# A change to a kernel

A Trainium2 kernel in raw Bass. Each change is traced through the code before it is run; then its result is given, and at the end why.

## The reference

~~~python
import jax, jax.numpy as jnp
from jax import lax
import numpy as np
D_MODEL = 1024
BATCH = 1
SEQ = 512
DEPTH = 2
CHUNK = 128
SGU_GROUPS = 8
SGU_WIDTH = D_MODEL
SGU_GROUP_DIM = SGU_WIDTH // SGU_GROUPS
SB_HEADS = 8
SB_HEAD_DIM = 128
SB_WIDTH = SB_HEADS * SB_HEAD_DIM
Q_BLOCK = 128
D_FF = 4 * D_MODEL
CONV_WIDTH = 3
N_MOD = 6
EPS = 1e-6
IN_COLS = 2 * SGU_WIDTH + 3 * SB_WIDTH + 2 * D_MODEL
kernel_name = "hybrid_sgu_stickbreaking_convffn_trunk"
def _rmsnorm(x, g):
    xf = x.astype(jnp.float32)
    y = xf * lax.rsqrt(jnp.mean(xf * xf, axis=-1, keepdims=True) + EPS)
    return (y * g.astype(jnp.float32)).astype(x.dtype)
def _layernorm(x, g):
    xf = x.astype(jnp.float32)
    mu = jnp.mean(xf, axis=-1, keepdims=True)
    var = jnp.mean(jnp.square(xf - mu), axis=-1, keepdims=True)
    return ((xf - mu) * lax.rsqrt(var + EPS) * g.astype(jnp.float32)).astype(x.dtype)
def _modulate(h, shift, scale):
    return h * (1.0 + scale[:, None, :]) + shift[:, None, :]
def _chunked_sgu(u, v, g_sgu, w_spatial, b_spatial):
    b, s, _ = v.shape
    vn = _layernorm(v, g_sgu)
    vc = vn.reshape(b, s // CHUNK, CHUNK, SGU_GROUPS, SGU_GROUP_DIM)
    causal = jnp.tril(jnp.ones((CHUNK, CHUNK), dtype=bool))
    w_masked = jnp.where(causal[None], w_spatial, 0.0).astype(v.dtype)
    f = jnp.einsum('gts,bcsgd->bctgd', w_masked, vc)
    f = f + jnp.transpose(b_spatial, (1, 0)).astype(v.dtype)[None, None, :, :, None]
    return u * f.reshape(b, s, SGU_WIDTH)
def _stick_breaking_attention(q, k, v):
    b, h, s, dh = q.shape
    nb = s // Q_BLOCK
    scale = SB_HEAD_DIM ** -0.5
    qf = q.astype(jnp.float32) * scale
    kf = k.astype(jnp.float32)
    vf = v.astype(jnp.float32)
    outs = []
    for i in range(nb):
        kv_len = (i + 1) * Q_BLOCK
        qb = qf[:, :, i * Q_BLOCK:kv_len]
        z = jnp.einsum('bhqd,bhkd->bhqk', qb, kf[:, :, :kv_len])
        q_pos = i * Q_BLOCK + jnp.arange(Q_BLOCK)
        mask = jnp.arange(kv_len)[None, :] < q_pos[:, None]
        log_1m_beta = jnp.where(mask, jax.nn.log_sigmoid(-z), 0.0)
        suffix = lax.cumsum(log_1m_beta, axis=3, reverse=True)
        attn = jnp.exp(jnp.where(mask, z + suffix, -jnp.inf))
        outs.append(jnp.einsum('bhqk,bhkd->bhqd', attn, vf[:, :, :kv_len]))
    out = jnp.concatenate(outs, axis=2)
    out = jnp.transpose(out, (0, 2, 1, 3)).reshape(b, s, h * dh)
    return out.astype(v.dtype)
def _token_mixer(h, w_in, g_sgu, w_spatial, b_spatial, w_a_out, w_b_out, w_o):
    b, s, _ = h.shape
    proj = h @ w_in
    split_at = np.cumsum([SGU_WIDTH, SGU_WIDTH, SB_WIDTH, SB_WIDTH, SB_WIDTH, D_MODEL])
    u_a, v_a, q_b, k_b, v_b, gate_a, gate_b = jnp.split(proj, split_at, axis=-1)
    y_a = _chunked_sgu(jax.nn.gelu(u_a, approximate=False), jax.nn.gelu(v_a, approximate=False),
                       g_sgu, w_spatial, b_spatial) @ w_a_out
    to_heads = lambda t: jnp.transpose(t.reshape(b, s, SB_HEADS, SB_HEAD_DIM), (0, 2, 1, 3))
    y_b = _stick_breaking_attention(to_heads(q_b), to_heads(k_b), to_heads(v_b)) @ w_b_out
    merged = jax.nn.sigmoid(gate_a) * y_a + jax.nn.sigmoid(gate_b) * y_b
    return merged @ w_o
def _conv_ffn(h, w_up, conv_w, conv_b, w_down):
    s = h.shape[1]
    up = h @ w_up
    up_p = jnp.pad(up, ((0, 0), (CONV_WIDTH - 1, 0), (0, 0)))
    conv = conv_b[None, None, :]
    for kk in range(CONV_WIDTH):
        conv = conv + conv_w[kk][None, None, :] * up_p[:, kk:kk + s, :]
    a, bval = jnp.split(conv, 2, axis=-1)
    return (jax.nn.gelu(a, approximate=True) * bval) @ w_down
def setup_inputs(seed: int = 0) -> dict:
    key = jax.random.key(seed)
    ks = jax.random.split(key, 20)
    L, D = DEPTH, D_MODEL
    nrm = lambda k, shape, sc: jax.random.normal(k, shape, jnp.float32) * sc
    return {
        "x": nrm(ks[0], (BATCH, SEQ, D), 1.0),
        "c": nrm(ks[1], (BATCH, D), 1.0),
        "w_ada": nrm(ks[2], (L, D, N_MOD * D), 0.1 * D ** -0.5),
        "b_ada": nrm(ks[3], (L, N_MOD * D), 0.05),
        "g_pre_mix": 1.0 + nrm(ks[4], (L, D), 0.05),
        "g_post_mix": 1.0 + nrm(ks[5], (L, D), 0.05),
        "g_pre_ffn": 1.0 + nrm(ks[6], (L, D), 0.05),
        "g_post_ffn": 1.0 + nrm(ks[7], (L, D), 0.05),
        "w_in": nrm(ks[8], (L, D, IN_COLS), D ** -0.5),
        "g_sgu": 1.0 + nrm(ks[9], (L, SGU_WIDTH), 0.05),
        "w_spatial": nrm(ks[10], (L, SGU_GROUPS, CHUNK, CHUNK), CHUNK ** -0.5),
        "b_spatial": 1.0 + nrm(ks[11], (L, SGU_GROUPS, CHUNK), 0.1),
        "w_a_out": nrm(ks[12], (L, SGU_WIDTH, D), SGU_WIDTH ** -0.5),
        "w_b_out": nrm(ks[13], (L, SB_WIDTH, D), SB_WIDTH ** -0.5),
        "w_o": nrm(ks[14], (L, D, D), D ** -0.5),
        "w_up": nrm(ks[15], (L, D, 2 * D_FF), D ** -0.5),
        "conv_w": nrm(ks[16], (L, CONV_WIDTH, 2 * D_FF), CONV_WIDTH ** -0.5),
        "conv_b": nrm(ks[17], (L, 2 * D_FF), 0.02),
        "w_down": nrm(ks[18], (L, D_FF, D), D_FF ** -0.5),
    }
def reference(x, c, w_ada, b_ada, g_pre_mix, g_post_mix, g_pre_ffn, g_post_ffn,
              w_in, g_sgu, w_spatial, b_spatial, w_a_out, w_b_out, w_o,
              w_up, conv_w, conv_b, w_down):
    c_act = jax.nn.silu(c)
    for l in range(DEPTH):
        mod = c_act @ w_ada[l] + b_ada[l]
        shift_m, scale_m, gate_m, shift_f, scale_f, gate_f = jnp.split(mod, N_MOD, axis=-1)
        h = _modulate(_rmsnorm(x, g_pre_mix[l]), shift_m, scale_m)
        y = _token_mixer(h, w_in[l], g_sgu[l], w_spatial[l], b_spatial[l],
                         w_a_out[l], w_b_out[l], w_o[l])
        x = x + (1.0 + gate_m)[:, None, :] * _rmsnorm(y, g_post_mix[l])
        h = _modulate(_rmsnorm(x, g_pre_ffn[l]), shift_f, scale_f)
        y = _conv_ffn(h, w_up[l], conv_w[l], conv_b[l], w_down[l])
        x = x + (1.0 + gate_f)[:, None, :] * _rmsnorm(y, g_post_ffn[l])
    return x
_drawn_inputs = setup_inputs
def setup_inputs(seed=0):
    import zlib
    import numpy as np
    out = dict(_drawn_inputs(seed))
    spreads = {}
    factors = {}
    for name, (base, spread) in spreads.items():
        noise = np.random.default_rng([zlib.crc32(name.encode()), seed]).standard_normal(out[name].shape)
        drawn = base * np.exp(spread * noise) if base else spread * noise
        out[name] = __import__('jax').numpy.asarray(drawn.astype(out[name].dtype))
    for name, factor in factors.items():
        out[name] = (out[name] * factor).astype(out[name].dtype)
    return out
~~~

## The kernel

This version passes the check below. Parts that the changes do not touch are left out, as marked.

~~~python
from contextlib import ExitStack
import concourse.bass as bass
from concourse import mybir
F32 = mybir.dt.float32
F32R = mybir.dt.float32r
BF16 = mybir.dt.bfloat16
ALU = mybir.AluOpType
ACT = mybir.ActivationFunctionType
P = 128
D = 1024
S = 512
DEPTH = 2
KT = D // P
NC = S // P
HEADS = 8
DFF = 4 * D
QUARTERS = 4
PAIRS = DFF // P
SCALE = float(P) ** -0.5
EPS = 1e-6
HALF = S // 2
U_V = 0
U_U = U_V + KT
U_HEAD = U_U + KT
U_GA = U_HEAD + 4 * HEADS
U_GB = U_GA + KT
U_O = U_GB + 2 * KT
U_FFN = U_O + KT
UPQ = PAIRS // QUARTERS
FQ = 2 * UPQ + KT
# ... lines 31 to 36 stand in the diff
        return k, slice(0, S)
    return 4 + k % 4, half(0 if k < 8 else 1)
C_BADA = 0
# ... lines 40 to 44 left out
C_CB = 88
# ... lines 46 to 49 left out
ADA_FIRST = 16
ADA_IN = MODS - ADA_FIRST
ADA_USES = ADA_IN + 1 + ADA_FIRST
def half(hf):
    return slice(hf * HALF, (hf + 1) * HALF)
def n_keys(j):
    return S - P * j
def build(nc, xT, cvec, w_stream, w_ada, cols_d, w_sp, b_sp, outT):
    with ExitStack() as ctx:
        def sb(name, shape, dt=F32):
            return ctx.enter_context(nc.sbuf_tensor(name, shape, dt))
        def sem(name):
            return ctx.enter_context(nc.semaphore(name))
        X = sb("X", [P, KT, S])
        HH, HL = sb("HH", [P, KT, S], F32R), sb("HL", [P, KT, S], F32R)
        AH, AL = sb("AH", [P, KT, S], F32R), sb("AL", [P, KT, S], F32R)
        OH, OL = sb("OH", [P, KT, S], F32R), sb("OL", [P, KT, S], F32R)
        M = sb("M", [P, KT, S])
        raw = sb("raw", [P, RAW, D])
        WH, WL = sb("WH", [P, RING, KT, P], F32R), sb("WL", [P, RING, KT, P], F32R)
        SC = sb("SC", [P, 14 * S], F32R)
        T = sb("T", [P, 5, S])
        ada = sb("ada", [P, D])
        cact = sb("cact", [P, D])
        cols = sb("cols", [P, DEPTH * COLS])
        mod = sb("mod", [P, DEPTH * MODS])
        acc = sb("acc", [P, ADA_FIRST])
        coef = sb("coef", [P, 3, KT])
# ... lines 78 to 84 stand in the diff
        mv = sb("mv", [P, NC, 2])
        rstd = sb("rstd", [P, NC])
        off = {j: sum(n_keys(i) for i in range(j)) for j in range(NC)}
        SPH = {j: SC[:, off[j]:off[j] + n_keys(j)] for j in range(NC)}
        SPL = {j: SC[:, 1280 + off[j]:1280 + off[j] + n_keys(j)] for j in range(NC)}
        ATH = {j: SPH[0] if j == 0 else SC[:, 2560 + off[j] - S:2560 + off[j] - S + n_keys(j)] for j in range(NC)}
# ... lines 91 to 95 left out
        Y_BANKS, X_BANKS = (6, 5), (7, 6)
        GA_BANKS = (0, 1, 2, 4)
        GB_BANKS = (5, 6, 7, 3)
        ps = [ctx.enter_context(nc.psum_tensor(f"ps{i}", [P, S], F32)) for i in range(8)]
        w_landed = [sem(f"w_landed{i}") for i in range(RAW)]
        w_hi, w_split, unit_done = sem("w_hi"), sem("w_split"), sem("unit_done")
        half_done = sem("half_done")
        x_landed, cols_landed, c_landed = sem("x_landed"), sem("cols_landed"), sem("c_landed")
        ada_landed, ada_used, ada_first = sem("ada_landed"), sem("ada_used"), sem("ada_first")
        ada0_landed = [sem(f"ada0_landed{i}") for i in range(3)]
        c_ready = sem("c_ready")
# ... lines 107 to 114 stand in the diff
        q_evac, k_evac, vb_evac, ao_evac = sem("q_evac"), sem("k_evac"), sem("vb_evac"), sem("ao_evac")
        q_split, k_split, vb_tr, vb_split = sem("q_split"), sem("k_split"), sem("vb_tr"), sem("vb_split")
        z_done, ln1p, sp_ready, sfx = sem("z_done"), sem("ln1p"), sem("sp_ready"), sem("sfx")
        arg_masked, attn32, attn_ready = sem("arg_masked"), sem("attn32"), sem("attn_ready")
# ... lines 119 to 127 stand in the diff
        def next_layer(l, size, k):
            return nc.s_assert_within(l * size + k + size, size, DEPTH * size - 1,
                                      skip_runtime_bounds_check_because="only where l + 1 is a layer")
        def col(l, c):
# ... lines 132 to 144 stand in the diff
                for s in range(RAW):
                    sp.wait_ge(w_split, i * RAW + (s + 1))
                    sp.dma_start(raw[:, s], w_stream[bass.ds(i * RAW + (s + RAW), 1)].rearrange("o p n -> (o p) n")
                                 ).then_inc(w_landed[s], 16)
            sp.wait_ge(x_new, (DEPTH * 2 + 1) * 2 * KT)
            sp.dma_start(outT, X[:, :, :]).then_inc(out_landed, 16)
            sp.wait_ge(out_landed, 16)
        @block.gpsimd
        def _(pool):
            nc.gpsimd.memset(ones[:, :], 1.0).then_inc(pool_consts, 1)
# ... lines 155 to 161 stand in the diff
                    pool.wait_ge(w_hi, i * RING + (s + 1))
                    nc.gpsimd.tensor_tensor(WL[:, s].rearrange("p k n -> p (k n)"), raw[:, s % RAW],
                                            WH[:, s].rearrange("p k n -> p (k n)").bitcast(F32),
                                            ALU.subtract).then_inc(w_split, 1)
        @block.scalar
        def _(act):
            def split(l, i, n):
                act.wait_ge(w_landed[n % RAW], (l * (UNITS // RAW) + i * (RING // RAW) + (n // RAW + 1)) * 16)
                act.wait_ge(unit_done, l * UNITS + i * RING + (n + 1))
                nc.scalar.activation(WH[:, n % RING].rearrange("p k n -> p (k n)"), raw[:, n % RAW],
                                     ACT.Copy).then_inc(w_hi, 1)
            def ahead(l, i, base, s):
                split(l, i, base + s + RING)
            def ready(l, i, base, s):
                act.wait_ge(unit_done, l * UNITS + i * 4 + (base + s + 1 + RING))
            def load_ada(l, j):
                act.wait_ge(ada_used, l * ADA_USES + j + 2)
                act.dma_start(ada[:, :], w_ada[bass.ds(l * MODS + (j + ADA_FIRST), 1)].rearrange("o p n -> (o p) n")
                              ).then_inc(ada_landed, 16)
            def square(n, hf, ms):
# ... lines 182 to 215 stand in the diff
                x_root(2 * l, 1)
                shifted(2 * l, 1)
                act.wait_ge(ada_used, l * ADA_USES + 1)
                act.dma_start(ada[:, :], b_sp[bass.ds(l, 1)].to_broadcast([P, D])).then_inc(bsp_landed, 16)
# ... lines 220 to 246 left out
                def head(h, first):
                    base = U_HEAD
# ... lines 249 to 304 left out
                with act.Fori(0, KT // 2) as i:
                    for s in range(4):
                        if s % 2 == 0:
                            ready(l, i, U_GB, s)
                            act.wait_ge(merged, l * KT + i * 2 + (s // 2 + 1))
                            nc.scalar.activation(T[:, s], ps[GB_BANKS[s]][:, :], ACT.Sigmoid).then_inc(gb_sig, 1)
                        ahead(l, i, U_GB, s)
                        load_ada(l, i * 4 + (2 * HEADS + s))
                nc.scalar.preload_act_table(ACT.Sqrt)
                act.wait_ge(merged, l * KT + (KT + 2))
# ... lines 315 to 338 stand in the diff
                def tap(l, q, i, s):
                    tile = q * UPQ + i * 2 + (s // 2 + PAIRS * (s % 2))
                    act.wait_ge(g_ready, (l * QUARTERS + q) * UPQ + i * 2 + (s // 2 + 1))
                    nc.scalar.activation(T[:, s], ps[s][:, :], ACT.Identity, scale=col(l, tile + (C_CW + 4 * PAIRS)),
                                         bias=col(l, tile + C_CB)).then_inc(tap2, 1)
                def quarter(q, last):
                    with act.Fori(0, UPQ // 2) as i:
                        for s in range(4):
# ... lines 347 to 356 left out
                            if s % 2:
                                act.wait_ge(conved, ((l * QUARTERS + q) * UPQ + i * 2) * 2 + (s + 4))
                                nc.scalar.activation(T[:, s - 1], T[:, s - 1], ACT.Gelu_apprx_tanh
                                                     ).then_inc(gelued, 1)
                    if not last:
                        for i in range(KT // 4):
                            for s in range(4):
                                ahead(l, q * (FQ // 4) + (2 * UPQ // 4 + i), U_FFN, s)
# ... lines 365 to 372 stand in the diff
                    quarter(q, False)
# ... lines 374 to 388 stand in the diff
                dve.wait_ge(unit_done, l * UNITS + i * 4 + (base + s + 1 + RING))
            def hi_lo(hi, lo, src, done):
                nc.vector.tensor_copy(hi, src)
                dve.drain()
                return nc.vector.tensor_tensor(lo, src, hi.bitcast(F32), ALU.subtract).then_inc(done, 1)
            def ada_unit(l, j):
                dve.wait_ge(ada_landed, l * MODS * 16 + (j + 1) * 16)
                nc.vector.tensor_tensor_reduce(out=ada[:, :], in0=ada[:, :], in1=cact[:, :], scale=1.0, scalar=0.0,
                                               op0=ALU.mult, op1=ALU.add, accum_out=acc[:, 0:1]).then_inc(ada_used, 1)
                dve.drain()
                nc.vector.tensor_tensor(mod[:, bass.ds(l * MODS + j + ADA_FIRST, 1)], acc[:, 0:1],
                                        col(l, j + (C_BADA + ADA_FIRST)), ALU.add)
                dve.drain()
            def modulation(sh, sc, g):
                nc.vector.tensor_copy(coef[:, 2], mod[:, bass.ds(sh, KT)])
# ... lines 404 to 414 stand in the diff
                    nc.vector.scalar_tensor_tensor(out=HL[:, m, t], in0=M[:, m, t],
# ... lines 416 to 423 stand in the diff
                    if m:
                        low(m - 1)
                low(KT - 1)
                dve.drain()
            def post_coef(l, which):
                gate, g = (GATE_F, C_GPOSTF) if which else (GATE_M, C_GPOSTM)
# ... lines 430 to 437 stand in the diff
                dve.drain()
                for m in ms:
# ... lines 440 to 455 stand in the diff
                                               accum_out=acc[:, k:k + 1]).then_inc(ada_first, 1)
            dve.drain()
# ... lines 458 to 463 stand in the diff
            dve.sem_inc(a_ready, 4)
            dve.sem_inc(q_split, 1)
            dve.sem_inc(k_split, 1)
            dve.sem_inc(o_split, 1)
# ... lines 468 to 488 stand in the diff
                with dve.Fori(0, KT // 4) as i:
                    for s in range(4):
# ... lines 491 to 499 left out
                for c in range(NC):
                    ins = nc.vector.bn_aggr(mv[:, c], stats[:, c])
# ... lines 502 to 509 left out
                for c in range(NC):
                    src = M_tok[:, c].rearrange("p (g d) -> p g d", g=KT)
                    nc.vector.tensor_copy(AH[:, :, c * P:(c + 1) * P], src)
                dve.drain()
                for c in range(NC):
                    src = M_tok[:, c].rearrange("p (g d) -> p g d", g=KT)
# ... lines 516 to 520 left out
                with dve.Fori(0, KT // 4) as i:
                    for s in range(4):
# ... lines 523 to 526 left out
                        bias = ada[:, bass.ds(g * P, P)].unsqueeze(1).to_broadcast([P, NC, P])
# ... lines 528 to 586 left out
                with dve.Fori(0, KT // 2) as i:
                    for s in (1, 3):
# ... lines 589 to 597 left out
                              AL[:, bass.ds(g, 1)].rearrange("p o t -> p (o t)"), T[:, s - 1], merged)
                        ada_unit(l, i * 4 + (2 * HEADS + s - 1))
# ... lines 600 to 628 stand in the diff
                    with dve.Fori(0, UPQ // 2) as i:
                        for s in range(4):
                            tile = q * UPQ + i * 2 + (s // 2 + PAIRS * (s % 2))
                            dve.wait_ge(tap2, ((l * QUARTERS + q) * UPQ + i * 2) * 2 + (s + 1))
# ... lines 633 to 659 left out
                    if not last:
                        for m in range(KT):
                            n = q * (FQ // 4) + (2 * UPQ // 4 + m // 4)
                            ready(l, n, U_FFN, m % 4)
                            nc.vector.tensor_tensor(M[:, m], M[:, m], ps[4 + m % 2][:, :], ALU.add
                                                    ).then_inc(dn_added, 1)
                        dve.drain()
# ... lines 667 to 735 stand in the diff
                    pe.wait_ge(v_gelu, l * KT + i * 4 + (s + 1))
                    pe.wait_ge(v_copied, l * KT + i * 4 + (s + 1))
                    for c in range(NC):
# ... lines 739 to 755 stand in the diff
                def spatial(g):
                    if g >= 2:
                        pe.wait_ge(a_ready, l * KT + g - 1 + 4)
                    for c in range(NC):
                        last = mm3(ps[4 + g % 2][:, c * P:(c + 1) * P], AH[:, g, c * P:(c + 1) * P],
                                   AL[:, g, c * P:(c + 1) * P], WSH[:, g * P:(g + 1) * P],
                                   WSL[:, g * P:(g + 1) * P], True, True)
                    last.then_inc(f_done, 1)
# ... lines 764 to 773 left out
                def suffix(h, js):
                    for j in js:
                        pe.wait_ge(sp_ready, l * 32 + h * 4 + (NC - j))
                        for k in range(j, NC):
                            at = (k - j) * P
                            for part in (SPH[k], SPL[k]):
                                last = nc.tensor.matmul(ps[4 + j][:, at:n_keys(j)],
# ... lines 781 to 783 left out
                def values(h):
                    pe.wait_ge(o_split, l * HEADS + h + 1)
                    pe.wait_ge(vb_split, l * HEADS + h + 1 + 1)
                    for j in (3, 2, 1, 0):
                        pe.wait_ge(attn_ready, l * 32 + h * 4 + (NC - j))
                        out = ps[3][:, j * P:S]
                        vh, vl = VH[:, j * P:(j + 1) * P], VL[:, j * P:(j + 1) * P]
                        nc.tensor.matmul(out, vh, ATH[j], start=j == NC - 1, stop=False, skip_group_check=True)
                        nc.tensor.matmul(out, vh, ATL[j], start=False, stop=False, skip_group_check=True)
                        last = nc.tensor.matmul(out, vl, ATH[j], start=False, stop=j == 0, skip_group_check=True)
                    last.then_inc(av_done, 1)
# ... lines 795 to 800 left out
                def head(h, first):
# ... lines 802 to 823 left out
                    for c in range(NC):
                        last = nc.tensor.transpose(ps[2][:, c * P:(c + 1) * P], T[:, 2, c * P:(c + 1) * P],
# ... lines 826 to 832 left out
                for u in range(KT):
# ... lines 834 to 842 left out
                    if u == 2:
                        values(HEADS - 1)
                pe.wait_ge(o_split, l * HEADS + HEADS + 1)
                pe.sem_inc(pe_stage, 1)
                with pe.Fori(0, KT // 2) as i:
# ... lines 848 to 895 stand in the diff
    from concourse.bass_utils import run_bass_kernel_spmd as run
    a = {k: np.asarray(v) for k, v in inputs.items()}
    L = DEPTH
    def units(w):
# ... lines 900 to 904 left out
    a_out, b_out, w_o, up = flat(a["w_a_out"]), flat(a["w_b_out"]), flat(a["w_o"]), flat(a["w_up"])
    pair = lambda *w: np.stack(w, axis=2).reshape(L, -1, P, KT * P)
    up = pair(up[:, :PAIRS], up[:, PAIRS:])
# ... lines 908 to 933 left out
~~~

## The check

Each version is built for the chip and then run in the instruction-level simulator with its race detector on. The run must end, and the outputs must be finite and agree with the reference within bounds. A version can fail by a data race, a semaphore race, a deadlock, NaN or inf, wrong values, a read of memory that it has not written, or a refusal by the build. The simulator fills memory that was never written with NaN and refuses most reads of bytes that still belong to an earlier tile.

## Change 1, to the kernel above

~~~diff
--- before.py
+++ after.py
@@ -31,6 +31,7 @@
 UNITS = U_FFN + QUARTERS * FQ
 RING = 4
 RAW = 2
+POSTED = {8: (0, 1, 2), 9: (3, 4, 5), 10: (6, 7)}
 DN_ITEMS = (QUARTERS - 1) * KT + 12
 def wo_item(k):
     if k < 4:
@@ -78,7 +79,8 @@
         eps = sb("eps", [P, 1])
         ident = sb("ident", [P, P])
         ones = sb("ones", [P, P])
-        tmp_tri = sb("tmp_tri", [P, P])
+        diag = sb("diag", [P, 2, P])
+        roots = sb("roots", [P, 2, 2])
         ntri, nones = sb("ntri", [P, P], F32R), sb("nones", [P, P], F32R)
         strict, negm = sb("strict", [P, P], BF16), sb("negm", [P, P], BF16)
         stats = sb("stats", [P, NC, 2, 6])
@@ -107,8 +109,10 @@
         bsp_landed, ws_landed = sem("bsp_landed"), sem("ws_landed")
         pool_consts, dve_consts = sem("pool_consts"), sem("dve_consts")
         ws_split = sem("ws_split")
-        xsq, xsum, xroot, xnorm, h_hi, h_ready = (sem(n) for n in ("xsq", "xsum", "xroot", "xnorm", "h_hi", "h_ready"))
-        y_sumsq, y_sum, y_root, x_new = (sem(n) for n in ("y_sumsq", "y_sum", "y_root", "x_new"))
+        xsq, xsum, xroot, x_inv, x_bc = (sem(n) for n in ("xsq", "xsum", "xroot", "x_inv", "x_bc"))
+        xnorm, h_hi, h_ready = sem("xnorm"), sem("h_hi"), sem("h_ready")
+        y_sq, y_acc, y_root, y_inv, y_bc = (sem(n) for n in ("y_sq", "y_acc", "y_root", "y_inv", "y_bc"))
+        x_new = sem("x_new")
         v_gelu, v_tr, v_copied = sem("v_gelu"), sem("v_tr"), sem("v_copied")
         ln_var, ln_root, vn_ready = sem("ln_var"), sem("ln_root"), sem("vn_ready")
         u_gelu, f_done, a_ready = sem("u_gelu"), sem("f_done"), sem("a_ready")
@@ -119,9 +123,9 @@
         av_done, o_split = sem("av_done"), sem("o_split")
         ga_sig, ga_used = sem("ga_sig"), sem("ga_used")
         gb_sig, merged = sem("gb_sig"), sem("merged")
-        wo_sq, wo_evac, wo_acc = sem("wo_sq"), sem("wo_evac"), sem("wo_acc")
+        wo_evac = sem("wo_evac")
         tap2, conved, gelued, g_ready = sem("tap2"), sem("conved"), sem("gelued"), sem("g_ready")
-        dn_added, dn_sq, dn_acc = sem("dn_added"), sem("dn_sq"), sem("dn_acc")
+        dn_added = sem("dn_added")
         out_landed = sem("out_landed")
         act_stage, dve_stage, pe_stage = sem("act_stage"), sem("dve_stage"), sem("pe_stage")
         block = ctx.enter_context(nc.Block())
@@ -132,13 +136,12 @@
             return cols[:, bass.ds(l * COLS + c, 1)]
         @block.sync
         def _(sp):
+            sp.dma_start(X[:, :, :], xT).then_inc(x_landed, 16)
             for k in range(ADA_FIRST):
                 if k >= 3:
                     sp.wait_ge(ada_first, k - 2)
                 sp.dma_start(ADA0[k % 3], w_ada[k]).then_inc(ada0_landed[k % 3], 16)
                 if k == 2:
-                    sp.dma_start(X[:, :, :], xT).then_inc(x_landed, 16)
-                if k == 8:
                     for n in range(RAW):
                         sp.dma_start(raw[:, n], w_stream[n]).then_inc(w_landed[n], 16)
             with sp.Fori(0, (DEPTH * UNITS - RAW) // RAW) as i:
@@ -155,7 +158,7 @@
             pool.wait_ge(pool_consts, 1)
             nc.gpsimd.affine_select(out=ident[:, :], in_=ones[:, :], pattern=[[-1, P]], compare_op=ALU.is_equal,
                                     fill=0.0, base=0, channel_multiplier=1)
-            nc.gpsimd.affine_select(out=tmp_tri[:, :], in_=ones[:, :], pattern=[[-1, P]], compare_op=ALU.is_ge,
+            nc.gpsimd.affine_select(out=diag[:, 0], in_=ones[:, :], pattern=[[-1, P]], compare_op=ALU.is_ge,
                                     fill=0.0, base=0, channel_multiplier=1).then_inc(pool_consts, 1)
             with pool.Fori(0, DEPTH * UNITS // RING) as i:
                 for s in range(RING):
@@ -182,34 +185,34 @@
                 for m in ms:
                     act.wait_ge(x_new, (n * 2 + hf) * KT + (m + 1))
                     nc.scalar.activation(M[:, m, half(hf)], X[:, m, half(hf)], ACT.Square).then_inc(xsq, 1)
-            def root(bank, hf, summed, rooted, count):
-                act.wait_ge(summed, count)
-                b = ps[bank][:, half(hf)]
-                nc.scalar.activation(b, b, ACT.Sqrt, bias=eps[:, 0:1], scale=1.0 / D).then_inc(rooted, 1)
+            def root(bank, hf, which, rooted):
+                nc.scalar.activation(roots[:, which], ps[bank][:, hf * HALF:hf * HALF + 2], ACT.Sqrt,
+                                     bias=eps[:, 0:1], scale=1.0 / D).then_inc(rooted, 1)
             def x_root(n, hf):
-                root(X_BANKS[hf], hf, xsum, xroot, n * 2 + (hf + 1))
+                act.wait_ge(xsum, n * 2 + (hf + 1))
+                root(X_BANKS[hf], hf, 0, xroot)
             def y_root_of(n, hf):
-                root(Y_BANKS[hf], hf, y_sum, y_root, n * 2 + (hf + 1))
-            def shifted(n, hf):
+                act.wait_ge(y_acc, n * 12 + (8 + 4 * hf + 2))
+                root(Y_BANKS[hf], hf, 1, y_root)
+            def shifted(n, hf, between=None):
                 for m in range(KT):
+                    if m == 4 and between:
+                        between()
                     act.wait_ge(xnorm, (n * 2 + hf) * KT + (m + 1))
                     nc.scalar.activation(HH[:, m, half(hf)], M[:, m, half(hf)], ACT.Identity,
                                          bias=coef[:, 2, m:m + 1]).then_inc(h_hi, 1)
-            def begin_layer(l):
-                for n in range(RING):
-                    split(l, 0, n)
-                square(2 * l, 0, range(KT))
-                x_root(2 * l, 0)
-                shifted(2 * l, 0)
             act.sem_inc(wo_evac, 2)
             act.dma_start(cact[:, :], cvec.to_broadcast([P, D])).then_inc(c_landed, 16)
             act.dma_start(cols[:, :], cols_d).then_inc(cols_landed, 16)
             act.wait_ge(c_landed, 16)
             nc.scalar.activation(cact[:, :], cact[:, :], ACT.Silu).then_inc(c_ready, 1)
+            act.wait_ge(x_landed, 16)
             act.wait_ge(dve_consts, 1)
-            act.sem_inc(act_stage, 1)
-            act.wait_ge(ada_first, ADA_FIRST)
-            begin_layer(0)
+            square(0, 0, range(KT))
+            x_root(0, 0)
+            for n in range(RING):
+                split(0, 0, n)
+            shifted(0, 0)
             act.sem_inc(act_stage, 1)
             with act.Fori(0, DEPTH) as l:
                 square(2 * l, 1, range(KT))
@@ -315,24 +318,21 @@
                 def wo_out(k):
                     u, cols_ = wo_item(k)
                     if 4 <= k < 8:
-                        act.wait_ge(half_done, l * 16 + (k + 1))
+                        act.wait_ge(half_done, l * 8 + (k - 4 + 1))
                     else:
                         ready(l, u // 4, U_O, u % 4)
-                    act.wait_ge(wo_acc, l * 12 + (k + 1))
-                    nc.scalar.activation(T[:, k % 2, cols_], ps[k % 2][:, cols_], ACT.Square).then_inc(wo_sq, 1)
+                    act.wait_ge(y_acc, l * 24 + (k + 1))
+                    nc.scalar.activation(T[:, k % 2, cols_], ps[k % 2][:, cols_], ACT.Square).then_inc(y_sq, 1)
                     nc.scalar.activation(M[:, u, cols_], ps[k % 2][:, cols_], ACT.Copy).then_inc(wo_evac, 1)
                     if not 4 <= k < 8:
                         ahead(l, u // 4, U_O, u % 4)
-                for k in range(8):
+                for k in range(12):
                     wo_out(k)
-                y_root_of(2 * l, 0)
-                for k, ms in ((8, (0,)), (9, (1, 2)), (10, (3, 4)), (11, ())):
-                    wo_out(k)
-                    square(2 * l + 1, 0, ms)
-                y_root_of(2 * l, 1)
-                square(2 * l + 1, 0, (5, 6, 7))
+                    if k == 7:
+                        y_root_of(2 * l, 0)
+                    square(2 * l + 1, 0, POSTED.get(k, ()))
                 x_root(2 * l + 1, 0)
-                shifted(2 * l + 1, 0)
+                shifted(2 * l + 1, 0, lambda: y_root_of(2 * l, 1))
                 square(2 * l + 1, 1, range(KT))
                 x_root(2 * l + 1, 1)
                 shifted(2 * l + 1, 1)
@@ -365,8 +365,8 @@
                 def dn_square(k):
                     u, cols_ = wo_item(k)
                     act.wait_ge(dn_added, l * DN_ITEMS + (DN_ITEMS - 12 + k + 1 + 2))
-                    act.wait_ge(dn_acc, l * 12 + (k + 1))
-                    nc.scalar.activation(T[:, k % 2, cols_], M[:, u, cols_], ACT.Square).then_inc(dn_sq, 1)
+                    act.wait_ge(y_acc, l * 24 + 12 + (k + 1))
+                    nc.scalar.activation(T[:, k % 2, cols_], M[:, u, cols_], ACT.Square).then_inc(y_sq, 1)
                 act.wait_ge(g_ready, l * PAIRS + 2)
                 act.sem_inc(act_stage, 1)
                 with act.Fori(0, QUARTERS - 1) as q:
@@ -374,15 +374,22 @@
                 act.wait_ge(g_ready, (l + 1) * PAIRS + 2 - UPQ)
                 quarter(QUARTERS - 1, True)
                 nc.scalar.preload_act_table(ACT.Sqrt)
-                for k in range(12):
+                for k in range(8):
                     dn_square(k)
                     if k < 4:
                         ahead(l, (QUARTERS - 1) * (FQ // 4) + 2 * UPQ // 4, U_FFN, k)
-                    if k == 8:
-                        y_root_of(2 * l + 1, 0)
-                y_root_of(2 * l + 1, 1)
+                y_root_of(2 * l + 1, 0)
                 with act.If(l < DEPTH - 1):
-                    begin_layer(l + 1)
+                    for k in range(8, 12):
+                        dn_square(k)
+                        square(2 * l + 2, 0, POSTED.get(k, ()))
+                        split(l + 1, 0, k - 8)
+                    x_root(2 * l + 2, 0)
+                    shifted(2 * l + 2, 0, lambda: y_root_of(2 * l + 1, 1))
+                with act.Else():
+                    for k in range(8, 12):
+                        dn_square(k)
+                    y_root_of(2 * l + 1, 1)
         @block.vector
         def _(dve):
             def ready(l, i, base, s):
@@ -404,11 +411,18 @@
                 nc.vector.scalar_tensor_tensor(out=coef[:, 0], in0=mod[:, bass.ds(sc, KT)], scalar=1.0,
                                                in1=cols[:, bass.ds(g, KT)], op0=ALU.add, op1=ALU.mult)
                 dve.drain()
-            def reciprocal(bank, hf, rooted, count):
+            def inverse(which, rooted, inverted, count):
                 dve.wait_ge(rooted, count)
-                nc.vector.reciprocal(ps[bank][:, half(hf)], ps[bank][:, half(hf)])
-                dve.drain()
-            def norm(n, hf):
+                nc.vector.reciprocal(roots[:, which], roots[:, which])
+                dve.drain()
+                for c in range(2):
+                    ins = nc.vector.tensor_scalar(diag[:, c], ident[:, :], roots[:, which, c:c + 1], None, ALU.mult)
+                ins.then_inc(inverted, 1)
+            def x_inverse(n, hf):
+                inverse(0, xroot, x_inv, n * 2 + (hf + 1))
+            def y_inverse(n, hf):
+                inverse(1, y_root, y_inv, n * 2 + (hf + 1))
+            def norm(n, hf, between={}):
                 t = half(hf)
                 def low(m):
                     dve.wait_ge(h_hi, (n * 2 + hf) * KT + (m + 1))
@@ -416,8 +430,10 @@
                                                    scalar=coef[:, 2, m:m + 1],
                                                    in1=HH[:, m, t].bitcast(F32), op0=ALU.add, op1=ALU.subtract
                                                    ).then_inc(h_ready, 1)
-                reciprocal(X_BANKS[hf], hf, xroot, n * 2 + (hf + 1))
+                dve.wait_ge(x_bc, n * 2 + (hf + 1))
                 for m in range(KT):
+                    if m in between:
+                        between[m]()
                     nc.vector.scalar_tensor_tensor(out=M[:, m, t], in0=X[:, m, t], scalar=coef[:, 0, m:m + 1],
                                                    in1=ps[X_BANKS[hf]][:, t], op0=ALU.mult, op1=ALU.mult
                                                    ).then_inc(xnorm, 1)
@@ -430,8 +446,9 @@
                 nc.vector.scalar_tensor_tensor(out=coef[:, 1], in0=mod[:, bass.ds(l * MODS + gate, KT)], scalar=1.0,
                                                in1=cols[:, bass.ds(l * COLS + g, KT)], op0=ALU.add, op1=ALU.mult)
                 dve.drain()
-            def post(hf, ms):
+            def post(n, hf, ms):
                 t = half(hf)
+                dve.wait_ge(y_bc, n * 2 + (hf + 1))
                 for m in ms:
                     nc.vector.scalar_tensor_tensor(out=M[:, m, t], in0=M[:, m, t], scalar=coef[:, 1, m:m + 1],
                                                    in1=ps[Y_BANKS[hf]][:, t], op0=ALU.mult, op1=ALU.mult)
@@ -440,16 +457,17 @@
                     nc.vector.tensor_tensor(X[:, m, t], X[:, m, t], M[:, m, t], ALU.add).then_inc(x_new, 1)
             dve.wait_ge(pool_consts, 2)
             nc.vector.memset(eps[:, :], EPS)
-            nc.vector.tensor_scalar(ntri[:, :], tmp_tri[:, :], -1.0, None, ALU.mult)
+            nc.vector.tensor_scalar(ntri[:, :], diag[:, 0], -1.0, None, ALU.mult)
             nc.vector.tensor_scalar(nones[:, :], ones[:, :], -1.0, None, ALU.mult)
-            nc.vector.tensor_scalar(strict[:, :], tmp_tri[:, :], -1.0, 1.0, ALU.mult, ALU.add)
-            nc.vector.tensor_scalar(negm[:, :], tmp_tri[:, :], -1e30, None, ALU.mult).then_inc(dve_consts, 1)
+            nc.vector.tensor_scalar(strict[:, :], diag[:, 0], -1.0, 1.0, ALU.mult, ALU.add)
+            nc.vector.tensor_scalar(negm[:, :], diag[:, 0], -1e30, None, ALU.mult).then_inc(dve_consts, 1)
             dve.drain()
+            dve.sem_inc(x_new, 2 * KT)
             dve.wait_ge(cols_landed, 16)
-            dve.wait_ge(x_landed, 16)
-            dve.sem_inc(x_new, 2 * KT)
             dve.wait_ge(c_ready, 1)
             for k in range(ADA_FIRST):
+                if k == 4:
+                    x_inverse(0, 0)
                 dve.wait_ge(ada0_landed[k % 3], 16 * (k // 3 + 1))
                 nc.vector.tensor_tensor_reduce(out=ADA0[k % 3], in0=ADA0[k % 3], in1=cact[:, :], scale=1.0,
                                                scalar=0.0, op0=ALU.mult, op1=ALU.add,
@@ -458,6 +476,7 @@
             nc.vector.tensor_tensor(mod[:, 0:ADA_FIRST], acc[:, :], cols[:, C_BADA:C_BADA + ADA_FIRST], ALU.add)
             dve.drain()
             modulation(SHIFT_M, SCALE_M, C_GPREM)
+            dve.wait_ge(x_landed, 16)
             norm(0, 0)
             dve.sem_inc(ada_used, 1)
             dve.sem_inc(v_copied, 2)
@@ -468,21 +487,20 @@
             dve.sem_inc(vb_split, 1)
             dve.sem_inc(ga_used, 4)
             dve.sem_inc(merged, 2)
-            dve.sem_inc(wo_acc, 2)
             dve.sem_inc(conved, 4)
             dve.sem_inc(g_ready, 2)
             dve.sem_inc(dn_added, 2)
-            dve.sem_inc(dn_acc, 2)
             with dve.Fori(0, DEPTH) as l:
                 with dve.If(l > 0):
                     for m in range(0, KT, 2):
-                        post(1, (m, m + 1))
+                        post(2 * l - 1, 1, (m, m + 1))
+                x_inverse(2 * l, 1)
                 norm(2 * l, 1)
                 dve.wait_ge(ws_landed, l * 16 + 16)
-                nc.vector.tensor_tensor(tmp_tri[:, :], strict[:, :], ident[:, :], ALU.add)
+                nc.vector.tensor_tensor(diag[:, 0], strict[:, :], ident[:, :], ALU.add)
                 dve.drain()
                 ws = T[:, 3:5].rearrange("p a b -> p (a b)").rearrange("p (g t) -> p g t", g=KT)
-                nc.vector.tensor_tensor(ws, ws, tmp_tri[:, :].unsqueeze(1).to_broadcast([P, KT, P]), ALU.mult)
+                nc.vector.tensor_tensor(ws, ws, diag[:, 0].unsqueeze(1).to_broadcast([P, KT, P]), ALU.mult)
                 dve.drain()
                 hi_lo(WSH, WSL, T[:, 3:5].rearrange("p a b -> p (a b)"), ws_split)
                 dve.drain()
@@ -600,29 +618,16 @@
                         ada_unit(l, i * 4 + (2 * HEADS + s))
                 modulation(l * MODS + SHIFT_F, l * MODS + SCALE_F, l * COLS + C_GPREF)
                 post_coef(l, 0)
-                nc.vector.memset(T[:, 2], 0.0)
-                dve.drain()
-                def add_squares(k, squared, added):
-                    _, cols_ = wo_item(k)
-                    dve.wait_ge(squared, l * 12 + (k + 1))
-                    nc.vector.tensor_tensor(T[:, 2, cols_], T[:, 2, cols_], T[:, k % 2, cols_], ALU.add
-                                            ).then_inc(added, 1)
-                    dve.drain()
-                for k in range(8):
-                    add_squares(k, wo_sq, wo_acc)
-                dve.drain().then_inc(y_sumsq, 1)
-                dve.wait_ge(wo_evac, l * 12 + 8 + 2)
-                reciprocal(Y_BANKS[0], 0, y_root, 4 * l + 1)
-                for k in range(8, 12):
-                    add_squares(k, wo_sq, wo_acc)
-                    if k == 11:
-                        dve.drain().then_inc(y_sumsq, 1)
-                    post(0, (2 * k - 16, 2 * k - 15))
-                dve.wait_ge(wo_evac, l * 12 + 12 + 2)
-                reciprocal(Y_BANKS[1], 1, y_root, 4 * l + 2)
-                norm(2 * l + 1, 0)
+                y_inverse(2 * l, 0)
+                dve.wait_ge(wo_evac, l * 12 + (8 + 2))
+                for ms in POSTED.values():
+                    post(2 * l, 0, ms)
+                x_inverse(2 * l + 1, 0)
+                norm(2 * l + 1, 0, {6: lambda: y_inverse(2 * l, 1)})
+                dve.wait_ge(wo_evac, l * 12 + (12 + 2))
                 for m in range(0, KT, 2):
-                    post(1, (m, m + 1))
+                    post(2 * l, 1, (m, m + 1))
+                x_inverse(2 * l + 1, 1)
                 norm(2 * l + 1, 1)
                 nc.vector.memset(M[:, :, :], 0.0)
                 def quarter(q, last):
@@ -667,69 +672,110 @@
                 def dn_add(k):
                     u, cols_ = wo_item(k)
                     if 4 <= k < 8:
-                        dve.wait_ge(half_done, l * 16 + (k + 9))
+                        dve.wait_ge(half_done, l * 8 + (k + 1))
                     else:
                         ready(l, (QUARTERS - 1) * (FQ // 4) + (2 * UPQ // 4 + u // 4), U_FFN, u % 4)
-                    nc.vector.tensor_tensor(M[:, u, cols_], M[:, u, cols_], ps[4 + k % 2][:, cols_], ALU.add
+                    nc.vector.tensor_tensor(M[:, u, cols_], M[:, u, cols_], ps[k % 2][:, cols_], ALU.add
                                             ).then_inc(dn_added, 1)
                 with dve.Fori(0, QUARTERS - 1) as q:
                     quarter(q, False)
                 quarter(QUARTERS - 1, True)
-                nc.vector.memset(T[:, 2], 0.0)
                 post_coef(l, 1)
                 for k in range(8):
                     dn_add(k)
-                    add_squares(k, dn_sq, dn_acc)
-                dve.drain().then_inc(y_sumsq, 1)
-                for k in range(8, 12):
+                y_inverse(2 * l + 1, 0)
+                for k in range(8, 11):
                     dn_add(k)
-                    if k == 8:
-                        add_squares(k, dn_sq, dn_acc)
-                        reciprocal(Y_BANKS[0], 0, y_root, 4 * l + 3)
-                    post(0, (2 * k - 16, 2 * k - 15))
-                    if k > 8:
-                        add_squares(k, dn_sq, dn_acc)
-                dve.drain().then_inc(y_sumsq, 1)
-                reciprocal(Y_BANKS[1], 1, y_root, 4 * l + 4)
+                    post(2 * l + 1, 0, POSTED[k])
                 with dve.If(l < DEPTH - 1):
                     modulation(next_layer(l, MODS, SHIFT_M), next_layer(l, MODS, SCALE_M),
                                next_layer(l, COLS, C_GPREM))
-                    norm(2 * l + 2, 0)
+                    dn_add(11)
+                    x_inverse(2 * l + 2, 0)
+                    norm(2 * l + 2, 0, {6: lambda: y_inverse(2 * l + 1, 1)})
                 with dve.Else():
+                    dn_add(11)
+                    y_inverse(2 * l + 1, 1)
                     for m in range(0, KT, 2):
-                        post(1, (m, m + 1))
+                        post(2 * l + 1, 1, (m, m + 1))
         @block.tensor
         def _(pe):
             def mm3(out, wh, wl, xh, xl, start, stop):
                 nc.tensor.matmul(out, wh, xh, start=start, stop=False)
                 nc.tensor.matmul(out, wh, xl, start=False, stop=False)
                 return nc.tensor.matmul(out, wl, xh, start=False, stop=stop)
-            def unit(l, i, base, s, bank, src, tiles=None, part=None):
+            def unit(l, i, base, s, bank, src, tiles=None, part=None, between={}):
                 t = slice(0, S) if part is None else half(part)
                 pe.wait_ge(w_split, l * UNITS + i * 4 + (base + s + 1))
                 for k in range(KT):
+                    if k in between:
+                        between[k]()
                     if tiles:
                         pe.wait_ge(tiles[0], tiles[1] + (k + 1))
                     last = mm3(ps[bank][:, t], WH[:, s, k], WL[:, s, k], src[0][:, k, t], src[1][:, k, t],
                                k == 0, k == KT - 1)
                 last.then_inc(half_done if part == 0 else unit_done, 1)
+            def together(l, base, units, n, hf, between={}):
+                t = half(hf)
+                for k in range(KT):
+                    if k in between:
+                        between[k]()
+                    pe.wait_ge(h_ready, (n * 2 + hf) * KT + (k + 1))
+                    for s in units:
+                        if k == 0 and hf == 0:
+                            pe.wait_ge(w_split, l * UNITS + (base + s + 1))
+                        last = mm3(ps[s][:, t], WH[:, s, k], WL[:, s, k], HH[:, k, t], HL[:, k, t],
+                                   k == 0, k == KT - 1)
+                        if k == KT - 1 and hf == 1:
+                            last.then_inc(unit_done, 1)
             H, A, O = (HH, HL), (AH, AL), (OH, OL)
+            def row_sum(bank, hf, sq, start, stop):
+                for c in range(2):
+                    last = nc.tensor.matmul(ps[bank][:, hf * HALF + c:hf * HALF + c + 1],
+                                            sq[:, hf * HALF + c * P:hf * HALF + (c + 1) * P], ones[:, 0:1],
+                                            start=start, stop=stop, skip_group_check=True)
+                return last
             def x_sum(n, hf, ms):
                 for m in ms:
                     pe.wait_ge(xsq, (n * 2 + hf) * KT + (m + 1))
-                    last = nc.tensor.matmul(ps[X_BANKS[hf]][:, half(hf)], ones[:, :], M[:, m, half(hf)],
-                                            start=m == 0, stop=m == KT - 1)
+                    last = row_sum(X_BANKS[hf], hf, M[:, m], m == 0, m == KT - 1)
                 if m == KT - 1:
                     last.then_inc(xsum, 1)
-            def y_sum_of(n, hf):
-                pe.wait_ge(y_sumsq, n * 2 + (hf + 1))
-                nc.tensor.matmul(ps[Y_BANKS[hf]][:, half(hf)], ones[:, :], T[:, 2, half(hf)], start=True, stop=True
-                                 ).then_inc(y_sum, 1)
+            def y_add(n, k):
+                pe.wait_ge(y_sq, n * 12 + (k + 1))
+                for hf in (0, 1) if k < 4 else (k // 8,):
+                    last = row_sum(Y_BANKS[hf], hf, T[:, k % 2], k == 0, k == 7 + 4 * hf)
+                last.then_inc(y_acc, 1)
+            def broadcast(bank, hf, inverted, done, count):
+                pe.wait_ge(inverted, count)
+                for c in range(2):
+                    last = nc.tensor.matmul(ps[bank][:, hf * HALF + c * P:hf * HALF + (c + 1) * P], ones[:, :],
+                                            diag[:, c], start=True, stop=True)
+                last.then_inc(done, 1)
+            def x_broadcast(n, hf):
+                broadcast(X_BANKS[hf], hf, x_inv, x_bc, n * 2 + (hf + 1))
+            def y_broadcast(n, hf):
+                broadcast(Y_BANKS[hf], hf, y_inv, y_bc, n * 2 + (hf + 1))
+            def last_outputs(n, output):
+                for k in range(12):
+                    between = {}
+                    if k:
+                        between[5] = lambda k=k: y_add(n, k - 1)
+                    output(k, between)
+                    if k == 8:
+                        y_broadcast(n, 0)
+            def begin(l, base, n, before):
+                together(l, base, range(4), n, 0, before)
+                x_sum(n, 1, range(KT))
+                x_broadcast(n, 1)
+                together(l, base, (0, 1), n, 1)
             pe.sem_inc(unit_done, RING)
             pe.sem_inc(v_tr, 4)
             pe.sem_inc(vb_tr, 1)
+            pe.sem_inc(y_acc, 2)
             pe.wait_ge(dve_consts, 1)
             x_sum(0, 0, range(KT))
+            x_broadcast(0, 0)
             pe.sem_inc(pe_stage, 1)
             with pe.Fori(0, DEPTH) as l:
                 def v_transpose(i, s):
@@ -739,17 +785,20 @@
                         last = nc.tensor.transpose(ps[4 + s % 2][:, c * P:(c + 1) * P], T[:, s, c * P:(c + 1) * P],
                                                    ident[:, :])
                     last.then_inc(v_tr, 1)
-                def first_half(base, n):
-                    for s in range(4):
-                        unit(l, 0, base, s, s, H, None if s else (h_ready, n * 2 * KT), 0)
-                    x_sum(n, 1, range(KT))
-                first_half(U_V, 2 * l)
+                pe.wait_ge(dn_added, l * DN_ITEMS + 2)
+                def add_before():
+                    with pe.If(l > 0):
+                        y_add(2 * l - 1, 11)
+                def broadcast_before():
+                    with pe.If(l > 0):
+                        y_broadcast(2 * l - 1, 1)
+                begin(l, U_V, 2 * l, {2: add_before, 5: broadcast_before})
                 for i in range(KT // 4):
                     for s in range(4):
                         if i:
                             unit(l, i, U_V, s, s, H)
-                        else:
-                            unit(l, i, U_V, s, s, H, None if s else (h_ready, (4 * l + 1) * KT), 1)
+                        elif s > 1:
+                            unit(l, i, U_V, s, s, H, None, 1)
                         if s:
                             v_transpose(i, s - 1)
                     v_transpose(i, 3)
@@ -848,48 +897,48 @@
                     for s in range(4):
                         pe.wait_ge(merged, l * KT + i * 2 + (s // 2 + 1))
                         unit(l, i, U_GB, s, GB_BANKS[s], O if s % 2 else H)
-                for k in range(12):
+                def wo_out(k, between):
                     u, _ = wo_item(k)
                     pe.wait_ge(wo_evac, l * 12 + (k + 1))
                     unit(l, u // 4, U_O, u % 4, k % 2, A, None if k else (merged, l * KT + 2),
-                         None if k < 4 else k // 8)
-                    if k == 8:
-                        y_sum_of(2 * l, 0)
-                x_sum(2 * l + 1, 0, range(5))
-                y_sum_of(2 * l, 1)
-                x_sum(2 * l + 1, 0, (5, 6, 7))
-                def up(q, i, part=None):
-                    for s in range(4):
+                         None if k < 4 else k // 8, between)
+                last_outputs(2 * l, wo_out)
+                x_sum(2 * l + 1, 0, range(KT))
+                x_broadcast(2 * l + 1, 0)
+                def up(q, i, units=range(4), part=None):
+                    for s in units:
                         pe.wait_ge(conved, ((l * QUARTERS + q) * UPQ + i * 2) * 2 + (s + 1))
-                        unit(l, q * (FQ // 4) + i, U_FFN, s, s, H,
-                             None if s or part is None else (h_ready, ((2 * l + 1) * 2 + part) * KT), part)
-                def down(q, k, added, part=None):
+                        unit(l, q * (FQ // 4) + i, U_FFN, s, s, H, None, part)
+                def down(q, k, added, bank, part=None, between={}):
                     u = k if part is None else 4 + k % 4
                     pe.wait_ge(dn_added, l * DN_ITEMS + added + (k + 1))
-                    unit(l, q * (FQ // 4) + (2 * UPQ // 4 + u // 4), U_FFN, u % 4, 4 + k % 2, O,
-                         None if k else (g_ready, (l * QUARTERS + q) * UPQ + 2), part)
-                up(0, 0, 0)
-                x_sum(2 * l + 1, 1, range(KT))
-                up(0, 0, 1)
+                    unit(l, q * (FQ // 4) + (2 * UPQ // 4 + u // 4), U_FFN, u % 4, bank, O,
+                         None if k else (g_ready, (l * QUARTERS + q) * UPQ + 2), part, between)
+                pe.wait_ge(wo_evac, l * 12 + (12 + 2))
+                pe.wait_ge(conved, l * PAIRS * 2 + 4)
+                begin(l, U_FFN, 2 * l + 1, {2: lambda: y_add(2 * l, 11), 5: lambda: y_broadcast(2 * l, 1)})
+                up(0, 0, (2, 3), 1)
                 pe.sem_inc(pe_stage, 1)
                 with pe.Fori(1, UPQ // 2) as i:
                     up(0, i)
                 for k in range(KT):
-                    down(0, k, 0)
+                    down(0, k, 0, 4 + k % 2)
                 with pe.Fori(1, QUARTERS - 1) as q:
                     with pe.Fori(0, UPQ // 2) as i:
                         up(q, i)
                     for k in range(KT):
-                        down(q, k, q * KT)
+                        down(q, k, q * KT, 4 + k % 2)
                 with pe.Fori(0, UPQ // 2) as i:
                     up(QUARTERS - 1, i)
-                for k in range(12):
-                    down(QUARTERS - 1, k, (QUARTERS - 1) * KT, None if k < 4 else k // 8)
-                    if k == 8:
-                        y_sum_of(2 * l + 1, 0)
-                y_sum_of(2 * l + 1, 1)
+                pe.wait_ge(conved, (l + 1) * PAIRS * 2 + (4 - 2))
+                last_outputs(2 * l + 1, lambda k, between: down(QUARTERS - 1, k, (QUARTERS - 1) * KT, k % 2,
+                                                                None if k < 4 else k // 8, between))
                 with pe.If(l < DEPTH - 1):
                     x_sum(2 * l + 2, 0, range(KT))
+                    x_broadcast(2 * l + 2, 0)
+                with pe.Else():
+                    y_add(2 * l + 1, 11)
+                    y_broadcast(2 * l + 1, 1)
 def kernel(**inputs):
     import numpy as np
     import concourse.bacc as bacc
~~~

### Trace

1. The diff, hunk by hunk.
   - Constants: `POSTED` is added.
   - SBUF: `tmp_tri` becomes `diag[P,2,P]`, and `roots[P,2,2]` is new.
   - Semaphores: `x_inv`, `x_bc`, `y_sq`, `y_acc`, `y_inv`, `y_bc` are new. `wo_sq`, `wo_acc`, `dn_sq`, `dn_acc`, `y_sumsq`, `y_sum` go.
   - SP: the X load comes first, and the raw loads move to `k == 2`.
   - Pool: `affine_select` writes `diag[:, 0]`.
   - Act: `root` reads two PSUM columns into `roots`. The prologue squares early. `wo_out` and `dn_square` count on `y_acc`. `y_root_of` moves into `shifted`.
   - DVE: `inverse` builds two diagonals. `norm` and `post` wait on broadcasts. `add_squares` goes. `dn_add` reads banks 0/1.
   - PE: `together`, `row_sum`, `y_add`, `broadcast`, `last_outputs` and `begin` are new. Banks 5, 6 and 7 carry sums and broadcasts.

2. Prologue. Act's `square(0, 0, ...)` waits `x_landed` 16, `dve_consts` 1 and `x_new` (raised by 16 before the ada loop). PE squares-sum, `xsum` 1, `xroot` 1, then DVE's `x_inverse(0, 0)` at k=4 writes `diag`. The earlier readers of `diag[:, 0]` (`ntri`, `strict`, `negm`) are on DVE and `dve.drain()` follows them. Is X read by DVE unlanded? `dve.wait_ge(x_landed, 16)` stands before `norm(0, 0)`. Whether `ADA0` shares bytes with M, which is now written while `ADA0` is in use, depends on lines left out; no guess is made.

3. `y_acc` counts. PE seeds 2, and each `y_add(n, k)` adds 1. Act's `wo_out(0)` waits l*24+1, `wo_out(2)` waits l*24+3, so the add of k=0 has read `T[:, 0]` before k=2 overwrites it. `wo_out(11)` waits l*24+12, i.e. adds 0 to 9. For the first half root, n*12+10 is eight adds; for the second, n*12+14 is twelve. All consistent.

4. Is there a cycle at k=7/8? Root 0 needs `y_add(n, 7)`, issued inside output 8 before its k=5 step. Output 8 needs `wo_evac` l*12+9, which is seven evacuations plus the seed of 2, already given. Then `y_root`, `y_inverse`, `y_broadcast` after output 8, and the posts. Act's `square` after `wo_out(8)` waits on those posts, and none waits on Act's later work. Closed.

5. Is there a cycle in `begin`? PE at k=2 issues `y_add(n, 11)`, needing Act's earlier square of output 11 and, of `h_ready`, 0 and 1 only. Act before m=4 waits that add, then roots. DVE before m=6 waits `y_root`, having issued low(0..4). PE at k=5 waits `y_inv`, which DVE gives at m=6 without needing PE's k=5. Closed.

6. `diag` reuse. The x diagonals are written, `norm` waits `x_bc`, and only then the `between[6]` call rewrites `diag`. `post` waits `y_bc` before the next `x_inverse`. The last `y_inverse` of layer 0 is followed in layer 1 by `post(2 * l - 1, 1, ...)`, which waits `y_bc` 4. `reciprocal` and `tensor_scalar` are separated by a drain. No overlap.

7. Banks in the last quarter. `down` now writes banks 0/1. PE waits `conved` (l+1)*64+2; with the seed of 4 that is 62 of 64 items in layer 0, so the last items in banks 0 and 1 are evacuated. `y_add(n, 0)` touches banks 6 and 5; bank 5 was read by quarter 2's item 7. Output 1 has waited `dn_added` 26 = 2 + 24 adds, so that read is over. The next layer's banks 0/1 are guarded by `pe.wait_ge(dn_added, l * DN_ITEMS + 2)`.

8. `half_done` and `unit_done`. `together` with hf=0 increments nothing. Output items 4..7 give 4, and the `down` items 4..7 give 4 more: l*8+1..4 and l*8+5..8 match the waits. `together` for (0, 1) with hf=1 and the units 2, 3 with part 1 keep four `unit_done`. Ring counts hold.

9. The accumulation itself. `row_sum` issues, for each m, c=0 into column hf*256 and c=1 into column hf*256+1 of the same bank, both over 128 output partitions, with `start=m == 0`. By hand for `x_sum(0, 0)` in bank 7:
   - m=0, c=0, start: all bits of the bank cleared, column 0 = s0, bit 0 set.
   - m=0, c=1, start: is the clear confined to column 1? The Trainium skill, on PSUM, says that `first_mm` clears the bits of the whole 2 KiB bank on every quadrant written, not the data. So bit 0 becomes clear again; column 1 = t0, bit 1 set.
   - m=1, c=0, no start: bit 0 is clear, so column 0 is overwritten with s1, and s0 is lost. Bit 0 is set.
   - m=1, c=1: bit 1 is set, column 1 = t0+t1.
   - m=4: column 0 = s1+..+s4, column 1 = t0+..+t4.
   - m=7: column 0 = s1+..+s7, column 1 complete.
   
   The two groups are open at once in one bank and the same quadrants, both with start.

10. Could the check model the clear per element only? The unchanged `values` argues otherwise: j=3 starts on `ps[3][:, 384:512]` alone, and j=2 then writes `[:, 256:512]` with `start=False`. That is right only if the bits of columns 256..383 were cleared by the narrow start. So the whole-bank clear is relied on. Could a group check in the simulator refuse the open groups? `skip_group_check=True` is passed in `row_sum`, so that check is off.

11. Do the y sums suffer too? `y_add(n, 0)` runs c=0 and c=1 with start in bank 6, and again in bank 5. Then `y_add(n, 1)` overwrites column c=0 in each. So output tile 0's squares are lost for tokens 0..127 and 256..383. Every RMS norm in both layers has this fault.

12. Size of the effect. Losing one of eight roughly equal tiles makes the mean square about 7/8 of its value, and the inverse root about 1/sqrt(0.875) = 1.069. No value is zero or negative, so no NaN follows. A pre-norm h 7 percent too big is fed to gelu, gates and attention. The post norms scale y again by about 1.069 before the addition to x, so the output error on half the tokens is a few percent of each branch, far beyond rounding in a kernel that splits operands hi/lo.

13. Operand legality of `row_sum`: stationary `sq` [128,128] F32, moving `ones[:, 0:1]` F32, output one fp32 column; both SBUF inputs, PSUM output. `broadcast` gives column sums of `diag`, i.e. the inverse per token on all partitions; its two starts, c=0 and c=1, are complete single matmuls, so the second clear costs nothing there. Only the multi-step sums are hurt.

14. Weighing. The waits, diagonals and bank handovers traced above close; `ADA0`'s placement remains unseen. The certain fault is the second start in `row_sum`, which discards the first tile of the even column in every RMS norm on every schedule. The forecast is a run that ends, with finite but wrong outputs.

Verdict before the run: it gives wrong values (chance of passing: 5 in 100).

### Result

The version gave wrong values.

~~~text
output 0 (1, 512, 1024): relative error 6.310e-02 (under 2e-2 is asked for); farthest at (0, 50, 668): -5.593465805053711 for -4.625788688659668
~~~

## Trying a fix

Step 9 found this fault: the second start in `row_sum` discards the even column's first tile. Step 12's few percent fits the 6.310e-02 against 2e-2, and token 50 of (0, 50, 668) lies in that column. Only `c == 0` may start, which mends `x_sum` and `y_add` together.

~~~diff
--- before.py
+++ after.py
@@ -734,5 +734,5 @@
                     last = nc.tensor.matmul(ps[bank][:, hf * HALF + c:hf * HALF + c + 1],
                                             sq[:, hf * HALF + c * P:hf * HALF + (c + 1) * P], ones[:, 0:1],
-                                            start=start, stop=stop, skip_group_check=True)
+                                            start=start and c == 0, stop=stop, skip_group_check=True)
                 return last
             def x_sum(n, hf, ms):
~~~

The single start clears the bank's bits, so the first `c=1` matmul finds its column clear and overwrites; all later ones add. The unchanged `values` relies on the same rule. The two starts in `broadcast` are complete products and can stay. No wait, count or byte of space changes, and the first run ended without a race. A second value fault hidden behind the wrong norms is the remaining risk, a small one. Chance of passing: 93 in 100.

The patched version passed the check.

The pass confirms the forecast: with one start for the two column sums that share a bank the outputs meet the bound, and no second value fault, race or deadlock showed behind it. The patch cures the fault, adds no order and keeps every part of the change. `broadcast` still starts twice in a bank, but each product there is complete, so it needs no mending. The patched version was not run on a chip, so a pass there is not shown.

## Why change 1 failed

The deciding rule is from the Trainium skill's page on PSUM: a start clears the written-bits of the whole 2 KiB bank on the quadrants written and leaves the data, and a matmul without a start overwrites where the bit is clear. Before the change, one matmul per tile covered a whole half in `x_sum`, and `y_sum_of` was a single complete matmul, so no second sum was open in the bank. A chip would be harmed by the double start: the skill reports this loss as measured on trn2, with no error raised.

The trace in hindsight. The forecast was right. Step 9 decided it by running the first tiles through the bits; step 10 confirmed the bank-wide clear from `values`, and step 11 named the damaged tokens. The 1.069 of step 12 recounts as 1/sqrt(0.875). Step 2 left open whether `ADA0` shares bytes with M, since those lines are left out. The patched version passed with only the start flag changed, so the simulator found no second fault there.

To carry over. When a change leaves two or more PSUM accumulations open at once in the same bank and quadrant, check that no matmul there has `start` while another of them has begun and still has matmuls to come, and that each later one begins on columns whose bits are clear or whose data is 0. Trace the bits through the second tile.
